# A change to a kernel

A Trainium2 kernel in Tile. Each change is traced through the code before it is run; then its result is given, and at the end why.

## The inputs

From the reference program:

~~~python
D_MODEL = 1024
BATCH = 1
SEQ = 256
DEPTH = 2
N_MIXERS = 2
N_ATTN_LAYERS = (DEPTH + 1) // 2
N_SSD_LAYERS = DEPTH // 2
MEM_LEN = 256
EPS = 1e-6
DA_HEAD_DIM = 64
DA_N_HEADS = D_MODEL // (2 * DA_HEAD_DIM)
DA_QK_WIDTH = DA_N_HEADS * 2 * DA_HEAD_DIM
DA_V_WIDTH = DA_N_HEADS * 2 * DA_HEAD_DIM
DA_IN_WIDTH = 2 * DA_QK_WIDTH + DA_V_WIDTH
Q_BLOCK = 128
ROPE_THETA = 10000.0
SSD_EXPAND = 2
SSD_D_INNER = SSD_EXPAND * D_MODEL
SSD_HEAD_DIM = 64
SSD_N_HEADS = SSD_D_INNER // SSD_HEAD_DIM
SSD_N_GROUPS = 8
SSD_HEADS_PER_GROUP = SSD_N_HEADS // SSD_N_GROUPS
SSD_D_STATE = 128
SSD_CONV_WIDTH = 4
SSD_CONV_DIM = SSD_D_INNER + 2 * SSD_N_GROUPS * SSD_D_STATE
SSD_IN_WIDTH = SSD_D_INNER + SSD_CONV_DIM + SSD_N_HEADS
SSD_CHUNK = 128
XA_N_HEADS = 4
XA_HEAD_DIM = D_MODEL // XA_N_HEADS
FFN_HIDDEN = 2816
kernel_name = "hybrid_diffattn_mamba2_macaron_memxattn"
~~~

The reference program's inputs, by name, type and shape:

~~~text
x: float32 [1, 256, 1024]
mem: float32 [1, 256, 1024]
positions: int32 [1, 256]
ffn1_norm: float32 [2, 1024]
ffn1_w_gate: float32 [2, 1024, 2816]
ffn1_w_up: float32 [2, 1024, 2816]
ffn1_w_down: float32 [2, 2816, 1024]
mix_norm: float32 [2, 1024]
da_w_in: float32 [1, 1024, 3072]
da_lambda_q1: float32 [1, 64]
da_lambda_k1: float32 [1, 64]
da_lambda_q2: float32 [1, 64]
da_lambda_k2: float32 [1, 64]
da_subln: float32 [1, 128]
da_w_out: float32 [1, 1024, 1024]
ssd_w_in: float32 [1, 1024, 6176]
ssd_conv_w: float32 [1, 4, 4096]
ssd_conv_b: float32 [1, 4096]
ssd_dt_bias: float32 [1, 32]
ssd_A_log: float32 [1, 32]
ssd_D: float32 [1, 32]
ssd_gnorm: float32 [1, 2048]
ssd_w_out: float32 [1, 2048, 1024]
xa_norm: float32 [2, 1024]
xa_mem_norm: float32 [2, 1024]
xa_w_q: float32 [2, 1024, 1024]
xa_w_kv: float32 [2, 1024, 2048]
xa_w_o: float32 [2, 1024, 1024]
ffn2_norm: float32 [2, 1024]
ffn2_w_gate: float32 [2, 1024, 2816]
ffn2_w_up: float32 [2, 1024, 2816]
ffn2_w_down: float32 [2, 2816, 1024]
final_norm: float32 [1024]
~~~

## The kernel

This version passes the check below. Parts that the changes do not touch are left out, as marked.

~~~python
from contextlib import ExitStack
import concourse.bass as bass
import concourse.tile as tile
from concourse import mybir
from concourse._compat import with_exitstack
F32 = mybir.dt.float32
F32R = mybir.dt.float32r
BF16 = mybir.dt.bfloat16
I32 = mybir.dt.int32
AF = mybir.ActivationFunctionType
ALU = mybir.AluOpType
AX = mybir.AxisListType
P = 128
S = 256
# ... lines 15 to 18 left out
EPS = 1e-6
AHEAD = 2
T = dict(gate=5.5, hid=3.0, turn=1.3, row=5.0, rot=5.5, probs=(1.0, 4.0, 7.0, 10.0), tp=8.5, heads=4.5, otp=6.5,
         xprobs=5.0, xtp=5.5, xo=3.0, evac=1.5)
TWO_PI = 6.283185307179586
C_ID, C_TRIU, C_MASK, C_INV, C_W = 0, 128, 256, 384, 416
# ... lines 25 to 30 left out
def _pieces(step):
# ... lines 32 to 36 left out
    for _ in range(3):
        c = Fraction(_b12(float(t)))
        out.append(float(c / Fraction(step)))
# ... lines 40 to 42 left out
def trunk(ctx, tc, a, out):
    nc = tc.nc
    const = ctx.enter_context(tc.tile_pool(name="const", bufs=1))
# ... lines 46 to 50 left out
    sm = ctx.enter_context(tc.tile_pool(name="sm", bufs=3))
# ... lines 52 to 59 left out
    def work(name, n=512, dt=F32):
        return wk.tile([P, n], dt, name=name, tag="v" if n <= 256 else "w")
    ident = const.tile([P, P], F32, name="ident")
    nc.scalar.dma_start(ident, a["cst"][:, C_ID:C_ID + P])
    rows0 = const.tile([KT + 1, P], F32, name="rows0")
    nc.scalar.dma_start(rows0, a["rows0"])
    h = [[const.tile([P, 512], F32, name=f"h{t}{c}") for c in range(2)] for t in range(2)]
# ... lines 67 to 72 left out
    cst = const.tile([P, C_W - P], F32, name="cst")
    triu = cst[:, C_TRIU - P:C_TRIU]
    neghalf = const.tile([P, 16], F32, name="neghalf")
    nc.gpsimd.memset(neghalf, -0.5)
    class Pipe:
# ... lines 78 to 80 left out
        def after(self, us, f):
            self.q.append((self.t + us, f))
# ... lines 83 to 89 left out
        def when(self, us, cond, f):
            self.after(us, lambda: f() if cond() else self.when(0.6, cond, f))
# ... lines 92 to 100 left out
    pipe = Pipe()
    units = []
    written = []
    class W:
        def __init__(self, src, k0, nk, c0, n):
            self.src, self.k0, self.nk, self.c0, self.n = src, k0, nk, c0, n
            self.t = None
        def load(self, k=None, nk=None):
# ... lines 109 to 116 left out
            nc.sync.dma_start(self.t[:, k:k + nk, :], self.src[r0:r0 + nk * P, self.c0:self.c0 + self.n]
                              .rearrange("(k p) c -> p k c", p=P))
    class Gran:
        def __init__(self, k0, nk, *parts, eng=None):
            self.k0, self.nk, self.parts, self.eng = k0, nk, parts, eng or nc.vector
            self.hi = None
        def split(self):
# ... lines 124 to 130 left out
            for w, c0, n in self.parts:
                w.load()
                src = w.t[:, self.k0 - w.k0:self.k0 - w.k0 + self.nk, c0:c0 + n]
                hv = self.hi[:, :, o:o + n]
                nc.scalar.copy(hv, src)
                self.eng.tensor_tensor(self.lo[:, :, o:o + n], src, hv.bitcast(F32), op=ALU.subtract)
# ... lines 137 to 143 left out
    def use(gr):
        for g in gr:
            ready(g.at + AHEAD + 1)
            yield g
    def run_units():
        for gs, _ in units:
            for g in gs:
                g.at = len(grans)
                grans.append(g)
# ... lines 153 to 168 left out
    def proj(kind, src, c0, ncol, norm, name, fins, eng=None):
        nk = 2048 // ncol
        ws = [W(src, k, nk, c0, ncol) for k in range(0, KT, nk)]
        for i, fin in enumerate(fins):
            def run(*gr, fin=fin):
                ps = v2(acc(name))
                for g in use(gr):
                    for k in range(g.nk):
                        kt = g.k0 + k
                        xh, xl = pipe.need(norm.x, kt)
                        for j in range(2):
                            js = slice(j * P, (j + 1) * P)
                            flags = (kt == 0 and j == 0, kt == KT - 1 and j == 1)
                            if kind == "a":
                                mm3(ps[:, j, :], g.hi[:, k, js], g.lo[:, k, js], xh, xl, *flags)
                            else:
                                mm3(ps[:, j, :], xh[:, js], xl[:, js], g.hi[:, k, :], g.lo[:, k, :], *flags)
                        pipe.pe(0.72)
                fin(ps)
            units.append(([Gran(k, 4, (ws[k // nk], 256 * i, 256), eng=eng if k and not i else None) for k in (0, 4)], run))
    def wide(parts, norm, name, fin, eng=None, single=False):
        ws = [[W(src, k, 4, c0, n) for k in range(0, KT, 4)] for src, c0, n in parts]
        def run(*gr):
            ps = [acc(name) for _ in range(2)]
            for g in use(gr):
                for k in range(g.nk):
                    kt = g.k0 + k
                    xh, xl = pipe.need(norm.x, kt)
                    if single and kt < 4:
                        for i, (l, r) in enumerate(((xh, g.hi), (xl, g.hi), (xh, g.lo))):
                            for t in range(2):
                                nc.tensor.matmul(ps[t], lhsT=l[:, t * P:(t + 1) * P], rhs=r[:, k, :],
                                                 start=kt == 0 and i == 0, stop=False)
                        pipe.pe(1.36)
                        continue
                    for t in range(2):
                        ts = slice(t * P, (t + 1) * P)
                        mm3(ps[t], xh[:, ts], xl[:, ts], g.hi[:, k, :], g.lo[:, k, :], kt == 0, kt == KT - 1)
                        pipe.pe(0.68)
            fin(ps)
        cut = [(k, 1) for k in range(KT)] if single else ((0, 2), (2, 2), (4, 2), (6, 2))
        units.append(([Gran(k, nk, *((w[k // 4], 0, n) for w, (_, _, n) in zip(ws, parts)),
                            eng=eng if k in ((3, 5) if single else (6,)) else None) for k, nk in cut], run))
    def out_b(src, nkt, lhs, fin, both=False):
        banks = [[], []]
        def run(*gr, half):
            if not banks[half]:
                banks[half] += [acc("out") for _ in range(2)]
            for g in use(gr):
                for k in range(g.nk):
                    kt = g.k0 + k
                    for t in range(2):
                        xh, xl = pipe.need(lhs, kt)
                        ts = slice(t * P, (t + 1) * P)
                        mm3(banks[half][t], xh[:, ts], xl[:, ts], g.hi[:, k, :], g.lo[:, k, :], kt == 0, kt == nkt - 1)
                        pipe.pe(0.68)
                    if kt == nkt - 1:
                        fin(half, banks[half])
        ks = range(0, nkt, 4)
        for half, k0 in ([(c, k) for k in ks for c in range(2)] if both else [(c, k) for c in range(2) for k in ks]):
            nk = min(4, nkt - k0)
            w = W(src, k0, nk, half * 512, 512)
            for k in range(k0, k0 + nk, 2):
                units.append(([Gran(k, 2, (w, 0, 512))], lambda *gr, half=half: run(*gr, half=half)))
    def split_act(dst_hi, dst_lo, src, scale):
        if not isinstance(src, (list, tuple)):
            dst_hi, dst_lo, src, scale = [dst_hi], [dst_lo], [src], [scale]
        for h_, s_, c_ in zip(dst_hi, src, scale):
# ... lines 237 to 245 stand in the diff
    class Norm:
        def __init__(self, gcol, first=False):
            self.g = gcol
            self.first = first
            self.src = h
            self.x = []
            self.ss = sm.tile([P, 16], F32, name="nss", tag="nss")
            self.n = 0
        def square(self, c):
            for t in range(2):
                junk = work("sq")
                nc.scalar.activation(junk, h[t][c], AF.Square, accum_out=self.ss[:, 2 * c + t:2 * c + t + 1])
            self.n += 1
            if self.n == 2:
                s = sm.tile([P, 16], F32, name="nsum", tag="nsum")
                nc.vector.tensor_tensor(s[:, 0:2], self.ss[:, 0:2], self.ss[:, 2:4], op=ALU.add)
                self.col = rpow(s[:, 0:2], 1.0 / D, 2, "rcol")
                if self.first:
                    pipe.after(1.5, self.scaled)
        def scaled(self):
            self.src = [[slot("hn") for _ in range(2)] for _ in range(2)]
            for c in range(2):
                for t in range(2):
                    nc.scalar.activation(self.src[t][c], h[t][c], AF.Copy, scale=self.col[:, t:t + 1])
                pipe.after(1.5 + 1.5 * c, lambda c=c: self.turn(c))
        def flip(self, c, i):
            ps = v2(small_ps("xt"))
            for j in range(2):
                f = (2 * i + j) * P
                for t in range(2):
                    nc.tensor.transpose(ps[:, j, t * P:(t + 1) * P], self.src[t][c][:, f:f + P], ident)
            return ps
        def put(self, k, *pss):
            x = [tuple(xp.tile([P, S], F32R, name=n, tag=n) for n in ("xh", "xl")) for _ in pss]
            split_act([xh for xh, _ in x], [xl for _, xl in x], pss, [self.g[:, k + j:k + j + 1] for j in range(len(pss))])
            self.x += x
        def turn(self, c):
            for i in range(2):
                ps = self.flip(c, i)
                self.put(4 * c + 2 * i, ps[:, 0, :], ps[:, 1, :])
        def add(self, c):
            def go():
# ... lines 288 to 291 left out
    def v2(t, j=2):
        return t.rearrange("p (j t) -> p j t", j=j)
    def upd(scale, norm):
        def fin(c, ps):
            for t in range(2):
                if scale == 1.0:
                    nc.vector.tensor_tensor(h[t][c], ps[t], h[t][c], op=ALU.add)
                else:
                    nc.vector.scalar_tensor_tensor(h[t][c], ps[t], scale, h[t][c], op0=ALU.mult, op1=ALU.add)
            norm.add(c)
        return fin
    cols0 = const.tile([P, KT + 1], F32, name="cols0")
    def begin(norm):
        nc.scalar.activation(lam, neghalf[:, 0:4], AF.Silu)
# ... lines 306 to 319 left out
        for i in range(2):
            ps = norm.flip(0, i)
            for j in range(2):
                k = 2 * i + j
                norm.put(k, ps[:, j, :])
# ... lines 325 to 327 left out
        def second():
            a = [norm.flip(1, i) for i in range(2)]
            for k in (4, 5, 6, 7):
                norm.put(k, a[k // 2 - 2][:, k % 2, :])
# ... lines 332 to 334 left out
        pipe.after(9.5, lambda: [norm.square(c) for c in range(2)])
        pipe.after(8.0, load_params)
    first_norm = nrm = Norm(cols0)
    pos_i = const.tile([P, 2], I32, name="pos")
    rows12 = slot("rows12")[:, :2 * P].rearrange("p (i c) -> p i c", i=2)
    rowpos = {nm: r for nm, r, _ in _rows()}
    vec = const.tile([P, 96], F32, name="vec")
    dtb, alog, dsk = vec[:, 0:32], vec[:, 32:64], vec[:, 64:96]
# ... lines 343 to 346 left out
    memt = [const.tile([P, S], F32, name=f"mem{j}") for j in range(KT)]
    mcol = const.tile([P, 16], F32, name="mcol")
    mnat = [[None, None], [None, None]]
    cols1 = const.tile([P, P], F32, name="cols1")
    cols2 = const.tile([P, P], F32, name="cols2")
    cossin = const.tile([P, 4, 32], F32, name="cossin")
    cos, sin = cossin[:, 0:2, :], cossin[:, 2:4, :]
    lam = const.tile([P, 4], F32, name="lam")
    mask_bf = const.tile([P, 3 * P], BF16, name="mask_bf")
    id_bf = const.tile([P, P], BF16, name="id_bf")
# ... lines 357 to 365 left out
    def param_cols():
        for src, dst in ((rows12[:, 0, :], cols1), (rows12[:, 1, :], cols2)):
            ps = small_ps("pcol")
            nc.tensor.transpose(ps[:, :P], src, ident)
            nc.vector.tensor_copy(dst, ps[:, :P])
# ... lines 371 to 381 left out
    def mem_prep():
        mss = sm.tile([P, 16], F32, name="mss", tag="mss", bufs=1)
        for t in range(2):
            for c in range(2):
                junk = work("junkm", 512)
                nc.scalar.activation(junk, mnat[t][c], AF.Square, accum_out=mss[:, 2 * c + t:2 * c + t + 1])
        nc.vector.tensor_tensor(mss[:, 4:6], mss[:, 0:2], mss[:, 2:4], op=ALU.add)
        nc.vector.tensor_scalar(mcol[:, 2:4], mss[:, 4:6], 1.0 / D, EPS, op0=ALU.mult, op1=ALU.add)
        nc.gpsimd.tensor_tensor(mcol[:, 0:2], mcol[:, 2:4], neghalf[:, 0:2], op=ALU.pow)
        for t in range(2):
            for c in range(2):
                nc.scalar.activation(mnat[t][c], mnat[t][c], AF.Copy, scale=mcol[:, t:t + 1])
        def turn(j):
# ... lines 395 to 397 left out
            nc.scalar.copy(memt[j], ps[:, :S])
        for j in range(KT):
            pipe.after(6.0 + 1.0 * j, lambda j=j: turn(j))
    def lam_col():
        pr = work("lampr", 128).rearrange("p (c d) -> p c d", c=2)
        l4 = lqk.rearrange("p (c t) d -> p c t d", t=2)
        tc.keep_in_program_order(nc.vector.tensor_tensor(pr, l4[:, :, 0, :], l4[:, :, 1, :], op=ALU.mult))
        nc.vector.tensor_reduce(lam[:, 0:2], pr, axis=AX.X, op=ALU.add)
# ... lines 406 to 409 left out
    def rope_tables():
        def work(name, n):
            return sm.tile([P, 64], F32, name=name, tag=name, bufs=2)
        ang = work("ang", S)
# ... lines 414 to 419 left out
        tot = work("tot", S)
        rest = ang
        first = True
        for step in (2.0 ** 19, 2.0 ** 7, 2.0 ** -5):
            big = 1.5 * 2.0 ** 23 * step
            part = work("part", S)
            v.tensor_scalar(part, rest, big, big, op0=ALU.add, op1=ALU.subtract)
            nr = work("nrest", S)
# ... lines 428 to 430 left out
            f = work("frac", S)
            k = work("whole", S)
            v.tensor_scalar(f, part, c1, None, op0=ALU.mult)
            v.tensor_scalar(k, f, 12582912.0, 12582912.0, op0=ALU.add, op1=ALU.subtract)
            v.tensor_tensor(f, f, k, op=ALU.subtract)
            v.scalar_tensor_tensor(f, part, c2, f, op0=ALU.mult, op1=ALU.add)
            if first:
                v.scalar_tensor_tensor(tot, part, c3, f, op0=ALU.mult, op1=ALU.add)
                first = False
            else:
                v.scalar_tensor_tensor(f, part, c3, f, op0=ALU.mult, op1=ALU.add)
                v.tensor_tensor(tot, tot, f, op=ALU.add)
        v.scalar_tensor_tensor(tot, rest, 1.0 / TWO_PI, tot, op0=ALU.mult, op1=ALU.add)
        k = work("whole2", S)
        v.tensor_scalar(k, tot, 12582912.0, 12582912.0, op0=ALU.add, op1=ALU.subtract)
        v.tensor_tensor(tot, tot, k, op=ALU.subtract)
        neg = work("neg", S)
        v.scalar_tensor_tensor(neg, tot, -1.0, tot, op0=ALU.mult, op1=ALU.max)
        v.tensor_scalar(neg, neg, -1.0, 0.25, op0=ALU.mult, op1=ALU.add)
        v.tensor_scalar(tot, tot, TWO_PI, 3.1415925, op0=ALU.mult, op1=ALU.min)
        v.tensor_scalar(tot, tot, -3.1415925, None, op0=ALU.max)
        nc.scalar.activation(cos.rearrange("p t f -> p (t f)"), neg, AF.Sin, scale=TWO_PI)
        nc.scalar.activation(sin.rearrange("p t f -> p (t f)"), tot, AF.Sin)
    def ffn_hidden(nm, l, norm, extra=None):
        hid = []
        box = {}
        def gated(c, ps, n):
            def run():
                box[c] = [work("gs") for _ in range(2)]
                for t in range(2):
                    nc.scalar.activation(box[c][t][:, :n], ps[t][:, :n], AF.Silu, scale=norm.col[:, t:t + 1])
# ... lines 462 to 469 left out
        def up_fin(c, o=0, n=512):
            def fin(ps):
# ... lines 472 to 474 left out
                for t in range(2):
                    nc.vector.scalar_tensor_tensor(us[t][:, :n], ps[t][:, o:o + n], norm.col[:, t:t + 1], us[t][:, :n],
# ... lines 477 to 482 left out
        def turn(us, n):
            for i in range(0, n // P, 2):
                tp = v2(small_ps("htp"))
# ... lines 486 to 488 left out
                hi = v2(slot("hid_hi", F32R))
                lo = v2(slot("hid_lo", F32R))
                nc.scalar.copy(hi, tp)
                nc.vector.tensor_tensor(lo, tp, hi.bitcast(F32), op=ALU.subtract)
                for j in range(2):
                    hid.append((hi[:, j, :], lo[:, j, :]))
        wg, wu = a[nm + "_w_gate"][l], a[nm + "_w_up"][l]
        first = {} if units else dict(single=True, eng=nc.gpsimd)
        for c in range(HID // 512):
            wide([(wg, c * 512, 512)], norm, "gate", gate_fin(c), **first)
            first = {}
            wide([(wu, c * 512, 512)], norm, "up", up_fin(c))
        c = HID // 512
        wide([(wg, c * 512, 256), (wu, c * 512, 256)], norm, "gateup", up_fin(c, 256, 256))
        return hid
    def ffn(nm, l, norm, nxt, extra=None):
        hid = ffn_hidden(nm, l, norm, extra)
        out_b(a[nm + "_w_down"][l], NHT, hid, upd(0.5, nxt))
    def diff_attention(norm, nxt, kv):
        w_in = a["da_w_in"][0]
# ... lines 509 to 513 left out
        def tables():
            t = const.tile([P, 6, 32], F32, name="cossinr")
            for i in range(2):
                nc.vector.tensor_scalar(t[:, i, :], cos[:, i, :], norm.col[:, i:i + 1], None, op0=ALU.mult)
                nc.vector.tensor_scalar(t[:, 2 + i, :], sin[:, i, :], norm.col[:, i:i + 1], None, op0=ALU.mult)
            nc.vector.tensor_scalar(t[:, 4:6, :], t[:, 2:4, :], -1.0, None, op0=ALU.mult)
            tab["t"] = t
        def rope(ps, key):
            b4 = [P, 8, 2, 32]
            r = "p (h x f) -> p h x f"
            rot = []
            for t in range(2):
# ... lines 526 to 528 left out
                nc.vector.tensor_tensor(t1.rearrange(r, x=2, f=32), x, c.unsqueeze(1).unsqueeze(1).broadcast_to(b4), op=ALU.mult)
                o = t2.rearrange(r, x=2, f=32)
                b3 = [P, 8, 32]
                nc.vector.tensor_tensor(o[:, :, 0, :], x[:, :, 1, :], n.unsqueeze(1).broadcast_to(b3), op=ALU.mult)
                nc.vector.tensor_tensor(o[:, :, 1, :], x[:, :, 0, :], s.unsqueeze(1).broadcast_to(b3), op=ALU.mult)
                nc.gpsimd.tensor_tensor(t1, t1, t2, op=ALU.add)
                rot.append(t1)
            def turn():
                for i in range(2):
                    tp = v2(small_ps("qkt"))
# ... lines 539 to 542 left out
                    q = v2(slot("qk"))
                    nc.scalar.copy(q, tp)
# ... lines 545 to 559 left out
        def probs(c, j):
# ... lines 561 to 571 left out
            for b in range(2):
# ... lines 573 to 576 left out
                p = work("p", 384)
                nc.scalar.activation(p[:, 0:128], s[:, 0:128], AF.Exp, scale=0.125,
                                     bias=st[:, 4 + 2 * b:5 + 2 * b], accum_out=st[:, 8 + 2 * b:9 + 2 * b])
                nc.scalar.activation(p[:, 128:384], s[:, 128:384], AF.Exp, scale=0.125,
                                     bias=st[:, 5 + 2 * b:6 + 2 * b], accum_out=st[:, 9 + 2 * b:10 + 2 * b])
                ps.append(p)
            nc.vector.reciprocal(st[:, 12:16], st[:, 8:12])
            nc.vector.tensor_scalar(st[:, 14:16], st[:, 14:16], nlam, None, op0=ALU.mult)
            for qb, sl in ((0, slice(0, 128)), (1, slice(128, 384))):
                nc.vector.tensor_scalar(ps[0][:, sl], ps[0][:, sl], st[:, 12 + qb:13 + qb], None, op0=ALU.mult)
                nc.vector.scalar_tensor_tensor(ps[0][:, sl], ps[1][:, sl], st[:, 14 + qb:15 + qb], ps[0][:, sl],
                                               op0=ALU.mult, op1=ALU.add)
            def turn():
# ... lines 590 to 592 left out
                at = slot("at")[:, :384]
                nc.scalar.copy(at, tp[:, 0:384])
                ats[2 * c + j] = at
            pipe.after(T["tp"], turn)
        def v_fin(c0):
            def fin(pv):
                for c in range(c0, c0 + 2):
                    v = v2(slot("v"))
                    cs = slice((c - c0) * 256, (c - c0 + 1) * 256)
                    for t in range(2):
                        nc.scalar.activation(v[:, t, :], pv[t][:, cs], AF.Copy, scale=norm.col[:, t:t + 1])
                    pipe.when(T["heads"] + 1.5 * (c - c0), lambda c=c: {2 * c, 2 * c + 1} <= ats.keys(), lambda c=c, v=v: heads(c, v))
# ... lines 605 to 607 left out
        def heads(c, v):
            po = acc("po").rearrange("p (j q e) -> p j q e", j=2, q=2)
            for j in range(2):
                at = ats[2 * c + j]
                vs = v[:, :, j * P:(j + 1) * P]
                nc.tensor.matmul(po[:, j, 0, :], lhsT=at[:, 0:128], rhs=vs[:, 0, :], start=j == 0, stop=False)
                nc.tensor.matmul(po[:, j, 1, :], lhsT=at[:, 128:256], rhs=vs[:, 0, :], start=False, stop=False)
                nc.tensor.matmul(po[:, j, 1, :], lhsT=at[:, 256:384], rhs=vs[:, 1, :], start=False, stop=j == 1)
            ss = sm.tile([P, 16], F32, name="ss", tag="ss")
            pof = po.rearrange("p j q e -> p (j q) e")
            for i in range(4):
                junk = work("junk", S)
                nc.scalar.activation(junk[:, :P], pof[:, i, :], AF.Square, accum_out=ss[:, i:i + 1])
            rc = rpow(ss[:, 0:4], 1.0 / P, 4, "orc")
            on = work("on").rearrange("p (i e) -> p i e", i=4)
            nc.vector.tensor_tensor(on, pof, rc[:, 0:4].unsqueeze(2).broadcast_to([P, 4, P]), op=ALU.mult)
            def turn():
# ... lines 625 to 630 left out
                for j in range(2):
                    ot[2 * c + j] = (hi[:, j * S:(j + 1) * S], lo[:, j * S:(j + 1) * S])
            pipe.after(T["otp"], turn)
        for c in range(2):
            wide([(w_in, c * 512, 512)], norm, "q", proj_fin(("q", c)))
            wide([(w_in, 1024 + c * 512, 512)], norm, "k", proj_fin(("k", c)))
        for c in range(2):
            wide([(w_in, 2048 + c * 512, 512)], norm, "v", v_fin(2 * c))
        kv.k_units(kv.k_split, cs=(0,))
        out_b(a["da_w_out"][0], KT, ot, upd(1.0, nxt), both=True)
    def split2(src, name):
        hi = v2(slot(name + "_hi", F32R))
        lo = v2(slot(name + "_lo", F32R))
        nc.scalar.copy(hi, src)
        nc.vector.tensor_tensor(lo, src, hi.bitcast(F32), op=ALU.subtract)
        return hi, lo
    class MemKV:
# ... lines 648 to 655 left out
        def prep(self):
            self.x.clear()
            for j in range(KT):
                if j % 2 == 0:
                    mh, ml = slot("mh", F32R), slot("ml", F32R)
                xh, xl = (m[:, j % 2 * S:(j % 2 + 1) * S] for m in (mh, ml))
                split_act(xh, xl, memt[j], self.g[:, j:j + 1])
                self.x.append((xh, xl))
        def k_units(self, then=None, cs=(0, 2)):
            def fin(c):
                def run(ps):
# ... lines 667 to 670 left out
                    k = v2(slot("mk"))
                    pipe.after(T["evac"], lambda: nc.scalar.copy(k, ps))
                    self.k[c] = k
                return run
            for c in cs:
                proj("a", a["xa_w_kv"][self.l], c * 256, 512, self, "mk", [fin(c), fin(c + 1)])
    def cross_attention(l, norm, kv, nxt):
# ... lines 678 to 680 left out
        def q_fin(c):
            def fin(ps):
# ... lines 683 to 686 left out
                if not sq:
                    sq.append(sm.tile([P, 16], F32, name="xsq", tag="xsq", bufs=2))
                    nc.vector.tensor_scalar(sq[0][:, 0:2], norm.col[:, 0:2], 0.0625, None, op0=ALU.mult)
# ... lines 690 to 692 left out
        def probs(c, q):
            sc = v2(acc("xs"))
# ... lines 695 to 702 left out
            p = v2(work("xp"))
            for qb in range(2):
                nc.scalar.activation(p[:, qb, :], sc[:, qb, :], AF.Exp, scale=sq[0][:, qb:qb + 1],
                                     bias=st[:, 2 + qb:3 + qb], accum_out=st[:, 4 + qb:5 + qb])
# ... lines 707 to 709 left out
            def turn():
                tp = v2(small_ps("xtp"))
                for m in range(2):
                    for qb in range(2):
                        nc.tensor.transpose(tp[:, m, qb * P:(qb + 1) * P], p[:, qb, m * P:(m + 1) * P], ident)
                pts[c] = split2(tp, "xpt")
            pipe.after(T["xtp"], turn)
        def v_fin(c0):
            def fin(ps):
                vs = {c: (v2(slot("mv_hi", F32R)), v2(slot("mv_lo", F32R))) for c in (c0, c0 + 1)}
                def part(c, t):
                    return ps[t][:, (c - c0) * 256:(c - c0 + 1) * 256]
                for t in range(2):
                    for c in vs:
                        nc.scalar.copy(vs[c][0][:, t, :], part(c, t))
                    for c in vs:
                        nc.vector.tensor_tensor(vs[c][1][:, t, :], part(c, t), vs[c][0][:, t, :].bitcast(F32), op=ALU.subtract)
                for c, (vh, vl) in vs.items():
                    pipe.when(T["xo"] + 1.0 * (c - c0), lambda c=c: c in pts, head(c, vh, vl))
            return fin
        def head(c, vh, vl):
            def run():
                po = v2(acc("xo"))
                for e in range(2):
                    for m in range(2):
                        es = slice(e * P, (e + 1) * P)
                        mm3(po[:, e, :], vh[:, m, es], vl[:, m, es], pts[c][0][:, m, :], pts[c][1][:, m, :],
                            e == 0 and m == 0, e == 1 and m == 1)
                hi, lo = split2(po, "xo")
                for e in range(2):
                    ot[2 * c + e] = (hi[:, e, :], lo[:, e, :])
            return run
        if l == 0:
            kv.k_units(kv.k_split, cs=(2,))
        for c in (0, 2):
            proj("a", a["xa_w_q"][l], c * 256, 512, norm, "xq", [q_fin(c), q_fin(c + 1)])
        for c in (0, 2):
            wide([(a["xa_w_kv"][l], 1024 + c * 256, 512)], kv, "mv", v_fin(c))
        out_b(a["xa_w_o"][l], KT, ot, upd(1.0, nxt), both=True)
    def ssd(norm, nxt, kv):
        w_in = a["ssd_w_in"][0]
        gn = cols1[:, rowpos["ssd_gnorm"]:rowpos["ssd_gnorm"] + 16]
        cb_ = cols1[:, rowpos["ssd_conv_b"]:rowpos["ssd_conv_b"] + 32]
        d32 = [P, 2, 32]
        dt = const.tile(d32, F32, name="dt")
        av = const.tile(d32, F32, name="av")
# ... lines 756 to 761 stand in the diff
        yt = [None] * 16
        S_ = [{} for _ in range(8)]
        evac = T["evac"]
        def z0_dt_unit():
            w, w2 = W(w_in, 0, KT, 0, 256), W(w_in, 0, KT, 6144, 32)
            def run(*gr):
                ps = [acc("zdt")[:, :288] for _ in range(2)]
                for g in use(gr):
                    for k in range(g.nk):
                        kt = g.k0 + k
                        for t in range(2):
                            xh, xl = pipe.need(norm.x, kt)
                            mm3(ps[t], xh[:, t * P:(t + 1) * P], xl[:, t * P:(t + 1) * P],
                                g.hi[:, k, :], g.lo[:, k, :], kt == 0, kt == KT - 1)
                            pipe.pe(0.4)
                def then():
                    zs0 = v2(slot("zs"))
                    for t in range(2):
                        nc.scalar.copy(zs0[:, t, :], ps[t][:, 0:256])
                    held.append(zs0)
                    dt_steps([p[:, 256:288] for p in ps])
                pipe.after(evac, then)
            units.append(([Gran(k, n, (w, 0, 256), (w2, 0, 32)) for k, n in ((0, 3), (3, 3), (6, 2))], run))
        def dt_steps(pd):
            xd = const.tile(d32, F32, name="dtx")
            u = const.tile(d32, F32, name="dtu")
            s = const.tile(d32, F32, name="dts")
            s2 = const.tile(d32, F32, name="dts2")
            nega = const.tile([P, 32], F32, name="nega")
            for t in range(2):
                v.tensor_tensor(xd[:, t, :], pd[t], dtb, op=ALU.add)
            v.scalar_tensor_tensor(u, xd, -1.0, xd, op0=ALU.mult, op1=ALU.min)
            nc.scalar.activation(nega, alog, AF.Exp)
            def second():
                nc.scalar.activation(u, u, AF.Exp)
                pipe.after(1.0, third)
            def third():
                v.tensor_scalar(s, u, 2.0, None, op0=ALU.add)
                v.reciprocal(s, s)
                v.tensor_tensor(s, s, u, op=ALU.mult)
                v.tensor_tensor(s2, s, s, op=ALU.mult)
                v.tensor_scalar(dt, s2, 2.0 / 17, None, op0=ALU.mult)
                for c in (15, 13, 11, 9, 7, 5, 3):
                    v.scalar_tensor_tensor(dt, dt, 2.0 / c, s2, op0=ALU.add, op1=ALU.mult)
# ... lines 806 to 811 stand in the diff
            pa = small_ps("acs")
            nc.tensor.matmul(pa[:, 0:64], lhsT=triu, rhs=av.rearrange("p t h -> p (t h)"), start=True, stop=False)
            nc.tensor.matmul(pa[:, 64:96], lhsT=triu[:, P - 1:P].broadcast_to([P, P]), rhs=av[:, 0, :],
                             start=False, stop=True)
            pt = small_ps("acst")
            for c in range(2):
                nc.tensor.matmul(pt[0:32, c * P:(c + 1) * P], lhsT=av[:, c, :], rhs=triu, start=c == 0, stop=c == 1)
            def out_of_psum():
                acst = const.tile([32, 2, P], F32, name="acst")
                v.tensor_copy(acst, pt[0:32, 0:2 * P].rearrange("p (c l) -> p c l", c=2))
                v.tensor_copy(acs, pa[:, 0:64].rearrange("p (t h) -> p t h", t=2))
                v.tensor_tensor(dte, pa[:, 64:96], acs[:, 0, :], op=ALU.subtract)
                scr = dram.tile([32, 2, P], F32, name="scr")
                nc.sync.dma_start(scr, acst)
                def exps():
                    nc.scalar.activation(eacs, acs[:, 1, :], AF.Exp)
                    nc.scalar.activation(dte, dte, AF.Exp)
                pipe.after(1.5, exps)
                def spread(g):
                    for c in range(2):
# ... lines 832 to 842 stand in the diff
            for r in range(4):
# ... lines 844 to 849 stand in the diff
            o = v2(slot(name))
            def tap(k, j):
# ... lines 852 to 858 stand in the diff
                for k in (2, 1, 0):
# ... lines 860 to 871 stand in the diff
            return t.unsqueeze(2).broadcast_to([P, 4, 64])
# ... lines 873 to 884 stand in the diff
            hs = slice(4 * g, 4 * g + 4)
            s = S_[g]
            def xs_fin(ps):
# ... lines 888 to 903 stand in the diff
                for c in range(2):
                    cs = slice(c * P, (c + 1) * P)
# ... lines 906 to 914 stand in the diff
            def turn_x():
                tx = v2(small_ps("tx"))
                for t in range(2):
                    for j in range(2):
                        nc.tensor.transpose(tx[:, t, j * P:(j + 1) * P], s["xs"][:, j, t * P:(t + 1) * P], ident)
                def go():
                    xn = v2(slot("xn"))
                    nc.scalar.copy(xn, tx)
                    xd = v2(slot("xd"))
                    r24 = "p t (r e) -> p t r e"
                    bh = [P, 2, 4, 64]
                    nc.gpsimd.tensor_tensor(xd.rearrange(r24, r=4), xn.rearrange(r24, r=4),
                                            dt[:, :, hs].unsqueeze(3).broadcast_to(bh), op=ALU.mult)
# ... lines 928 to 936 stand in the diff
                nc.tensor.matmul(pst, lhsT=s["bn"], rhs=s["xe"], start=True, stop=True)
                py = v2(acc("py"))
                for c in range(2):
                    for r in range(4):
                        e = slice(r * 64, (r + 1) * 64)
                        nc.tensor.matmul(py[:, c, e], lhsT=E[g, c][:, r, :], rhs=s["xd"][:, c, e],
                                         start=c == 0 and r == 0, stop=c == 1 and r == 3)
                def go():
                    s["st"] = work("state", S)
                    nc.scalar.copy(s["st"], pst)
                    s["y"] = v2(slot("y"))
                    v.tensor_tensor(s["y"], py, s["xn"], op=ALU.add)
                    pipe.when(2.5, lambda: "zs" in s, state)
                pipe.after(evac, go)
            def state():
                pof = small_ps("pof")[:, :S]
                nc.tensor.matmul(pof, lhsT=s["c"][:, P:2 * P], rhs=s["st"], start=True, stop=True)
                y = s["y"]
                ss = sm.tile([P, 16], F32, name="yss", tag="ss")
# ... lines 956 to 962 stand in the diff
                    for t in range(2):
                        junk = work("junk", S)
                        nc.scalar.activation(junk, y[:, t, :], AF.Square, accum_out=ss[:, t:t + 1])
                def scale():
                    for t in range(2):
# ... lines 968 to 974 stand in the diff
                ty = v2(small_ps("ty"))
                for j in range(2):
                    for t in range(2):
                        nc.tensor.transpose(ty[:, j, t * P:(t + 1) * P], s["y"][:, t, j * P:(j + 1) * P], ident)
                def go():
                    hi = v2(slot("y_hi", F32R))
                    lo = v2(slot("y_lo", F32R))
                    js = range(2)
                    split_act([hi[:, j, :] for j in js], [lo[:, j, :] for j in js], [ty[:, j, :] for j in js],
                              [gn[:, 2 * g + j:2 * g + j + 1] for j in js])
                    for j in js:
                        yt[2 * g + j] = (hi[:, j, :], lo[:, j, :])
                pipe.after(0.7, go)
            crosses[g] = cross
            return xs_fin, z_fin
        written.append(len(units))
        kv.k_units(cs=(0,))
        z0_dt_unit()
        kv.k_units(cs=(2,))
        for i in range(4):
# ... lines 995 to 1006 stand in the diff
        y = h
        fn = []
        fss = sm.tile([P, 16], F32, name="fss", tag="fss", bufs=1)
        def final_gain():
            for c in range(2):
                fn.append(slot("fn"))
                nc.gpsimd.dma_start(fn[c], a["vec"][352 + c * 512:352 + (c + 1) * 512].partition_broadcast(P))
        hid = ffn_hidden("ffn2", 1, norm, {4: final_gain})
        def mms(o, t, g, k, cs, kt, stop):
            xh, xl = pipe.need(hid, kt)
            ts = slice(t * P, (t + 1) * P)
            mm3(o, xh[:, ts], xl[:, ts], g.hi[:, k, cs], g.lo[:, k, cs], kt == 0, stop)
            pipe.pe(0.68 * (cs.stop - cs.start) / 512)
        def evac(o, t, q):
            yv = y[t][q // 2][:, q % 2 * 256:q % 2 * 256 + 256]
            nc.vector.scalar_tensor_tensor(yv, o, 0.5, yv, op0=ALU.mult, op1=ALU.add)
            junk = work("junk", S)
            nc.vector.scalar_tensor_tensor(junk, yv, 1.0, yv, op0=ALU.mult, op1=ALU.mult,
                                           accum_out=fss[:, 4 * t + q:4 * t + q + 1])
            if q == 2:
                nc.vector.tensor_reduce(fss[:, 8 + t:9 + t], fss[:, 4 * t:4 * t + 3], axis=AX.X, op=ALU.add)
                nc.vector.tensor_scalar(fss[:, 8 + t:9 + t], fss[:, 8 + t:9 + t], 1.0 / D, EPS,
                                        op0=ALU.mult, op1=ALU.add)
            rc = fss[:, 12 + t:13 + t]
            if q == 3:
                nc.vector.scalar_tensor_tensor(fss[:, 10 + t:11 + t], fss[:, 4 * t + 3:4 * t + 4], 1.0 / D,
                                               fss[:, 8 + t:9 + t], op0=ALU.mult, op1=ALU.add)
                nc.gpsimd.tensor_tensor(rc, fss[:, 10 + t:11 + t], neghalf[:, 0:1], op=ALU.pow)
            gain = fn[q // 2][:, q % 2 * 256:q % 2 * 256 + 256]
            if q < 3:
                nc.vector.tensor_tensor(yv, yv, gain, op=ALU.mult)
                return
            cols = out[0, t * P:(t + 1) * P, :].rearrange("p (q c) -> p q c", q=4)
            quarter = [y[t][i // 2][:, i % 2 * 256:i % 2 * 256 + 256] for i in range(4)]
            nc.vector.scalar_tensor_tensor(yv, yv, rc, gain, op0=ALU.mult, op1=ALU.mult)
            nc.sync.dma_start(cols[:, 3, :], yv)
            for i in (0, 1):
                nc.scalar.activation(quarter[i], quarter[i], AF.Copy, scale=rc)
                nc.scalar.dma_start(cols[:, i, :], quarter[i])
            nc.vector.tensor_scalar(quarter[2], quarter[2], rc, None, op0=ALU.mult)
            nc.sync.dma_start(cols[:, 2, :], quarter[2])
        for half in range(2):
            banks = {}
            def run(*gr, half=half, banks=banks):
                ready(gr[-1].at + AHEAD)
                last_ = gr[-1].k0 + gr[-1].nk == NHT
                keys = [(0, 0, 512)] + ([(1, 0, 256), (1, 256, 512)] if half else [(1, 0, 512)])
                for t, c0, c1 in keys:
# ... lines 1055 to 1061 left out
                    if last_:
                        for q in range((c1 - c0) // 256):
                            evac(b[:, q * 256:(q + 1) * 256], t, 2 * half + c0 // 256 + q)
            cuts = [4, 4, 4, 4, 6] if half else [4, 4, 4, 4, 4, 2]
            k0 = 0
            for nk in cuts:
                ws = {k: W(a["ffn2_w_down"][1], k, min(4, k0 + nk - k), half * 512, 512) for k in range(k0, k0 + nk, 4)}
                units.append(([Gran(k, 2, (ws[k0 + (k - k0) // 4 * 4], 0, 512)) for k in range(k0, k0 + nk, 2)], run))
# ... lines 1070 to 1087 left out
def _rows():
    out, r = [], 0
    for nm, n in (("ffn1_norm", 16), ("mix_norm", 16), ("xa_norm", 16), ("xa_mem_norm", 16), ("ffn2_norm", 16),
                  ("ssd_gnorm", 16), ("ssd_conv_b", 32), ("ssd_conv_w", 128)):
        out.append((nm, r, n))
# ... lines 1093 to 1115 left out
def kernel(**inputs):
# ... lines 1117 to 1123 left out
    out = nc.dram_tensor("out_0_dram", (1, S, D), F32, kind="ExternalOutput").ap()
# ... lines 1125 to 1128 left out
~~~

## The check

Each version is built for the chip and then run in the instruction-level simulator with its race detector on. The run must end, and the outputs must be finite and agree with the reference within bounds. A version can fail by a data race, a semaphore race, a deadlock, NaN or inf, wrong values, a read of memory that it has not written, or a refusal by the build. The simulator fills memory that was never written with NaN and refuses most reads of bytes that still belong to an earlier tile. Tile gives a tile its slot at its first write; tiles of one tag take their slots in the order in which the code first writes them, while other ready work may be reordered; a deadlock over slots is found when the kernel is built.

## Change 1, to the kernel above

~~~diff
--- before.py
+++ after.py
@@ -237,9 +237,9 @@
             nc.scalar.activation(h_, s_, AF.Copy, scale=c_)
         for h_, l_, s_, c_ in zip(dst_hi, dst_lo, src, scale):
             nc.vector.scalar_tensor_tensor(l_, s_, c_, h_.bitcast(F32), op0=ALU.mult, op1=ALU.subtract)
-    def rpow(src, scale, n, name):
+    def rpow(src, scale, n, name, eps=EPS):
         m = sm.tile([P, 16], F32, name="msq", tag="msq")
-        nc.vector.tensor_scalar(m[:, :n], src, scale, EPS, op0=ALU.mult, op1=ALU.add)
+        nc.vector.tensor_scalar(m[:, :n], src, scale, eps, op0=ALU.mult, op1=ALU.add)
         c = sm.tile([P, 16], F32, name=name, tag=name)
         nc.gpsimd.tensor_tensor(c[:, :n], m[:, :n], neghalf[:, :n], op=ALU.pow)
         return c
@@ -756,6 +756,7 @@
         acs = const.tile(d32, F32, name="acs")
         eacs = const.tile([P, 32], F32, name="eacs")
         dte = const.tile([P, 32], F32, name="dte")
+        dskh = const.tile([P, 32], F32, name="dskh")
         E = {}
         held = []
         v = nc.vector
@@ -806,6 +807,8 @@
                 v.scalar_tensor_tensor(dt, dt, 2.0, s, op0=ALU.add, op1=ALU.mult)
                 v.scalar_tensor_tensor(dt, xd, 0.0, dt, op0=ALU.max, op1=ALU.add)
                 v.scalar_tensor_tensor(av, dt, -1.0, nega.unsqueeze(1).broadcast_to(d32), op0=ALU.mult, op1=ALU.mult)
+                v.tensor_scalar(dt, dt, 0.5, None, op0=ALU.mult)
+                v.tensor_scalar(dskh, dsk, 0.5, None, op0=ALU.mult)
                 pipe.after(5.0, sums)
             pipe.after(1.0, second)
         def sums():
@@ -832,11 +835,11 @@
                         E[g, c] = slot("E").rearrange("p (r l) -> p r l", r=4)
                         nc.sync.dma_start(E[g, c], scr[4 * g:4 * g + 4, c, :].partition_broadcast(P))
                 for g in range(8):
-                    pipe.after(0.5 if g < 4 else 24.0 + 7.0 * (g - 4), lambda g=g: spread(g))
+                    at = (9.0, 36.0, 47.0, 64.5, 80.5, 98.0, 114.0, 120.0)[g]
+                    pipe.after(max(0.5, at - 16.0), lambda g=g: spread(g))
                     for c in range(2):
-                        i = 2 * g + c
-                        pipe.after(6.0 + 1.3 * i if g < 4 else 33.0 + 4.0 * (i - 8), lambda g=g, c=c: decay(g, c))
-                    pipe.after((14.0, 16.0, 33.5, 36.0, 67.5, 70.0, 72.5, 75.0)[g], lambda g=g: decay2(g))
+                        pipe.after(max(6.0, at - 4.5) + 1.5 * c, lambda g=g, c=c: decay(g, c))
+                    pipe.after(at, lambda g=g: decay2(g))
             pipe.after(0.7, out_of_psum)
         def decay(g, c):
             e = E[g, c]
@@ -844,6 +847,7 @@
                 i = 4 * g + r
                 nc.scalar.activation(e[:, r, :], e[:, r, :], AF.Relu, scale=-1.0, bias=acs[:, c, i:i + 1])
         def decay2(g):
+            print("decay2", g, pipe.t)
             for c in range(2):
                 nc.scalar.activation(E[g, c], E[g, c], AF.Exp, scale=-1.0)
         def conv(ps, ch, name, wait):
@@ -852,7 +856,8 @@
                 return cols2[:, k * 32 + ch[j]:k * 32 + ch[j] + 1]
             def taps():
                 for j in range(2):
-                    nc.scalar.activation(o[:, j, :], ps[:, j, :], AF.Copy, scale=tap(3, j))
+                    nc.scalar.activation(o[:, j, :], ps[:, j, :], AF.Identity, scale=tap(3, j),
+                                         bias=cb_[:, ch[j]:ch[j] + 1])
                 for j in range(2):
                     pipe.after(1.5 * j, lambda j=j: others(j))
             def others(j):
@@ -860,12 +865,20 @@
                     d = 3 - k
                     v.scalar_tensor_tensor(o[:, j, d:], ps[:, j, :S - d], tap(k, j), o[:, j, d:],
                                            op0=ALU.mult, op1=ALU.add)
-            def silu():
-                for j in range(2):
-                    nc.scalar.activation(o[:, j, :], o[:, j, :], AF.Silu, bias=cb_[:, ch[j]:ch[j] + 1])
             pipe.after(evac, taps)
-            pipe.after(wait, silu)
+            pipe.after(wait, lambda: silu2(o, o, o, v))
             return o
+        def silu2(dst, src, keep, eng):
+            th = work("th")
+            if isinstance(src, list):
+                for t in range(2):
+                    nc.scalar.activation(th[:, t * S:(t + 1) * S], src[t], AF.Tanh, scale=0.5)
+                for t in range(2):
+                    v.scalar_tensor_tensor(dst[:, t, :], th[:, t * S:(t + 1) * S], 1.0, src[t], op0=ALU.add, op1=ALU.mult)
+            else:
+                th = v2(th)
+                nc.scalar.activation(th, src, AF.Tanh, scale=0.5)
+                eng.scalar_tensor_tensor(dst, th, 1.0, keep, op0=ALU.add, op1=ALU.mult)
         def r4(t):
             return t.rearrange("p (r e) -> p r e", r=4)
         def b4(t):
@@ -873,12 +886,12 @@
         def bc_fin(i, which):
             def fin(ps):
                 ch = (16 if which == "b" else 24) + 2 * i
-                t = conv(ps, (ch, ch + 1), which, 12.3 if which == "b" else 6.7)
+                t = conv(ps, (ch, ch + 1), which, 6.5)
                 for j in range(2):
                     g = 2 * i + j
                     S_[g][which] = t[:, j, :]
                     if which == "c":
-                        pipe.after(10.0 + 2.5 * j, crosses[g])
+                        pipe.after(10.0 + (6.0 if i == 3 else 18.0) * j, crosses[g])
             return fin
         crosses = {}
         def group(g):
@@ -888,16 +901,16 @@
                 s["xs"] = conv(ps, (2 * g, 2 * g + 1), "xs", 6.5)
                 if g == 0:
                     s["zs"] = held.pop()
-                    pipe.after(6.5, lambda: nc.scalar.activation(s["zs"], s["zs"], AF.Silu))
+                    pipe.after(1.0, lambda: silu2(s["zs"], s["zs"], s["zs"], v))
                 pipe.after(9.5, turn_x)
             def z_fin(ps):
                 zs = v2(slot("zs"))
                 def go():
-                    for t in range(2):
-                        nc.scalar.activation(zs[:, t, :], ps[t], AF.Silu)
+                    silu2(zs, ps, None, v)
                     s["zs"] = zs
                 pipe.after(evac, go)
             def cross():
+                print("cross", g, pipe.t)
                 tb = small_ps("tb")
                 nc.tensor.transpose(tb[:, 0:P], s["b"][:, 0:P], ident)
                 pcb = small_ps("pcb").rearrange("p (c l) -> p c l", l=P)
@@ -906,9 +919,10 @@
                     nc.tensor.matmul(pcb[:, c, :], lhsT=s["b"][:, cs], rhs=s["c"][:, cs], start=c == 0, stop=c == 1)
                 def go():
                     s["bn"] = work("bn", P)
-                    nc.scalar.copy(s["bn"], tb[:, 0:P])
+                    nc.scalar.mul(s["bn"], tb[:, 0:P], 0.5)
                     cbm = work("cbm", S).rearrange("p (c l) -> p c l", c=2)
-                    v.tensor_tensor(cbm, pcb[:, 0:2, :], triu.unsqueeze(1).broadcast_to([P, 2, P]), op=ALU.mult)
+                    v.scalar_tensor_tensor(cbm, pcb[:, 0:2, :], 0.25, triu.unsqueeze(1).broadcast_to([P, 2, P]),
+                                           op0=ALU.mult, op1=ALU.mult)
                     for c in range(2):
                         v.tensor_tensor(E[g, c], E[g, c], cbm[:, c, :].unsqueeze(1).broadcast_to([P, 4, P]), op=ALU.mult)
                 pipe.after(evac, go)
@@ -928,9 +942,9 @@
                     xe = work("xe", S)
                     nc.gpsimd.tensor_tensor(r4(xe), r4(xd[:, 0, :]), b4(dte[:, hs]), op=ALU.mult)
                     nc.gpsimd.tensor_tensor(xn.rearrange(r24, r=4), xn.rearrange(r24, r=4),
-                                            dsk[:, hs].unsqueeze(1).unsqueeze(3).broadcast_to(bh), op=ALU.mult)
+                                            dskh[:, hs].unsqueeze(1).unsqueeze(3).broadcast_to(bh), op=ALU.mult)
                     s.update(xn=xn, xd=xd, xe=xe)
-                    pipe.after(8.5, inner)
+                    pipe.when(8.5, lambda: "bn" in s, inner)
                 pipe.after(evac, go)
             def inner():
                 pst = small_ps("pst")[:, :S]
@@ -956,7 +970,7 @@
                 rc = []
                 def gate():
                     yo = work("yo", S)
-                    v.tensor_tensor(r4(yo), r4(pof), b4(eacs[:, hs]), op=ALU.mult)
+                    v.scalar_tensor_tensor(r4(yo), r4(pof), 0.5, b4(eacs[:, hs]), op0=ALU.mult, op1=ALU.mult)
                     v.tensor_tensor(y[:, 1, :], y[:, 1, :], yo, op=ALU.add)
                     v.tensor_tensor(y, y, s["zs"], op=ALU.mult)
                 def square():
@@ -968,7 +982,7 @@
                         nc.scalar.activation(y[:, t, :], y[:, t, :], AF.Copy, scale=rc[0][:, t:t + 1])
                 pipe.after(evac, gate)
                 pipe.after(evac + 4.5, square)
-                pipe.after(evac + 7.0, lambda: rc.append(rpow(ss[:, 0:2], 1.0 / 256, 2, "yrc")))
+                pipe.after(evac + 7.0, lambda: rc.append(rpow(ss[:, 0:2], 1.0 / 256, 2, "yrc", 4 * EPS)))
                 pipe.after(evac + 10.0, scale)
                 pipe.after(evac + 13.0, turn_y)
             def turn_y():
@@ -995,12 +1009,18 @@
             fx, fz = zip(group(2 * i), group(2 * i + 1))
             proj("a", w_in, 4096 + 256 * i, 256, norm, "b", [bc_fin(i, "b")])
             proj("a", w_in, 5120 + 256 * i, 256, norm, "c", [bc_fin(i, "c")])
-            proj("a", w_in, 2048 + 512 * i, 512, norm, "xs", fx)
+            def xs(j):
+                proj("a", w_in, 2048 + 512 * i + 256 * j, 256, norm, "xs", [fx[j]])
+            xs(0)
+            if i == 3:
+                xs(1)
             if i == 0:
                 proj("b", w_in, 256, 256, norm, "z", [lambda ps, f=fz[1]: f([ps[:, t, :] for t in range(2)])])
             else:
                 wide([(w_in, 512 * i, 512)], norm, "z",
                      lambda ps, fz=fz: [f([p[:, j * 256:(j + 1) * 256] for p in ps]) for j, f in enumerate(fz)])
+            if i < 3:
+                xs(1)
         out_b(a["ssd_w_out"][0], 16, yt, upd(1.0, nxt), both=True)
         written.append(len(units))
     def last(norm):
~~~

### Trace

**Step 1. The diff, hunk by hunk.**
- `rpow` gains `eps=EPS`; tiles `msq` and `rcol` keep shapes and tags.
- `dskh`: a new const tile [P, 32], 128 bytes per partition.
- `third`: after `av`, `dt` is halved in place and `dskh` is written from `dsk`.
- `out_of_psum`: new times for `spread`, `decay`, `decay2`; same E slots and `scr`.
- `decay2` and `cross`: a `print` each.
- `taps`: Copy becomes Identity with bias `cb_`. The `silu` function is replaced by `silu2`, with a new `work("th")` of 512 columns, tag "w".
- `bc_fin`: wait 6.5 for both kinds; the second cross moves to +28, or +16 for i == 3.
- `xs_fin` and `z_fin`: `silu2` on `zs`.
- `cross` go: `bn` times 0.5, `cbm` times 0.25.
- `turn_x`: `dskh` for `dsk`; `inner` now waits for "bn".
- `state`: `yo` times 0.5, eps `4 * EPS`.
- Unit loop: the 512-column xs projection becomes two of 256, the second placed after z when i < 3.

**Step 2. Do the factors cancel?** `silu2` forms (tanh(x/2) + 1)·x, which is 2·silu(x). So b, c, xs and zs are all doubled.
- `xd` = 2x · dt/2, the right value.
- `xn` = 2x · dsk/2, right.
- `bn` = 2b · 0.5 = b, so the state product `pst` is right.
- `cbm` = 2b · 2c · 0.25, right.
- `pof` uses 2c, and `yo` multiplies it by 0.5, right.
- `y` times `zs` is doubled. Its mean square is four times as large, `4 * EPS` matches, and the reciprocal root is half; `scale` removes the factor exactly.

No printed consumer of these four is left without its factor.

**Step 3. Does halving `dt` spoil `av` or the sums?** `av` is computed from `dt` on the line before the halving, on the same engine, and Tile orders the write after that read. `sums` reads only `av`. The other printed reader of `dt` is `turn_x`, which wants the half. `dskh` is written in `third`, far ahead of the first `turn_x` (timed below), and its source `dsk` is a slice of `vec`.

**Step 4. Is adding the bias early the same convolution?** `taps` writes all of `o[:, j, :]` as tap3·ps + bias. `others` then adds into `o[:, j, d:]`, and `silu2` takes the sum. The bias enters once, since the old biased activation is gone. Index `ch[j]` reaches 31, inside the 32 columns of `cb_`. `others` falls at 1.5 and 3.0 after the fin, plus rounding by pe steps below 1 each; `silu2` is at 6.5, later. For "b" the wait drops from 12.3 to 6.5, still after the last tap.

**Step 5. Are the new operands legal?** In the list branch `th` is [P, 512]; halves of 256 match `src[t]` and `dst[:, t, :]`. `scalar_tensor_tensor` has `th` in SBUF and `src[t]` in PSUM. The Trainium skill's PSUM page warns that a second PSUM input on VectorE reads as zeros; here there is one. `cbm` has `pcb` in PSUM with `triu` in SBUF, and `yo` has `pof` in PSUM with `eacs` in SBUF, again one each. In the other branch `dst` and `keep` are the same access pattern, fully coincident, so no shifted overlap arises. Both callers of `z_fin` pass Python lists, so `isinstance(src, list)` picks the right branch; `held.pop()` gives a tile view and goes the other way.

Does Tanh reach a wrong table? The skill's ScalarE page puts tanh in the exp set and says loads are placed by the compiler; the cost is time only.

**Step 6. Does `decay2` precede `cross` for every group?** This matters: if the `cbm` multiply came first, Exp would be taken of the product, or `E[g, c]` would be missing. Put time 0 at the end of `z0_dt_unit`. `out_of_psum` then runs at 1.5 + 1.0 + 1.0 + 5.0 + 0.7 = 9.2. A 256-column proj advances 8 × 0.72 = 5.76; a wide unit advances 16 × 0.68 = 10.88; `k_units(cs=(2,))` takes 11.52.

- i = 0: b ends 17.3, c 23.0, xs0 28.8, z 34.6, xs1 40.3.
- i = 1: c 51.8, xs0 57.6, z 68.5, xs1 74.2.
- i = 2: c 85.8, xs0 91.5, z 102.4, xs1 108.2.
- i = 3: c 119.7, xs 125.4 and 131.2, z 142.1.

Cross (c + 10, then the +18 or +6 offset): 33.0, 51.0, 61.8, 79.8, 95.8, 113.8, 129.7, 135.7.
`decay2` (9.2 + at): 18.2, 45.2, 56.2, 73.7, 89.7, 107.2, 123.2, 129.2.

Every group has a margin of at least 5.6, and the multiply comes 1.5 later still. The body of `Pipe` is left out, so other advances of `t` are unseen; the margins are nearly uniform, which suits a schedule set from the two prints.

**Step 7. Order inside the decay chain.** For g = 0: spread 0.5, decay 6.0 and 7.5, `decay2` 9. For g = 3: 48.5, 60 and 61.5, 64.5. For g = 7: 104, 115.5 and 117, 120. `E[g, c]` exists before `decay` each time, and Tile orders the DMA with its reader.

**Step 8. Does `inner` find `bn` and the multiplied E?** `inner` is due at the xs end + 19.5: g0 48.3 against `bn` at 34.5; g1 59.8 against 52.5; g7 150.7 against 137.2. The added `pipe.when` guards it anyway, and `bn` is set in the same `go` that multiplies E, so both are issued together. `state` still waits for "zs"; for g6 `zs` is issued at about 143.6, before `state`.

**Step 9. Can slots deadlock?** E slots were taken for g ≥ 4 at 24 to 45 and held to the end; now they are taken at 64.5 to 104, so fewer live at once: about four groups. Pressure falls. `th` in tag "w" is freed after one vector step. `bn` lives at most about 14, no longer than before. Buffer counts are in left-out lines, so this stays a residual risk.

**Step 10. The split xs units.** `nk = 2048 // 256 = 8`, so there is one W of [8, 256], the same bytes as [4, 512]; `ws[k // nk]` is `ws[0]`. Columns 2048 + 512i + 256j reach 4096 at the top and touch neither b nor z. `fx[j]` is bound at the call. PSUM per fin is one `acc`, as before.

**Step 11. Weighing.** The scale algebra is complete, operands are legal and issue order holds. The riskiest new access is the `cbm` multiply into `E[g, c]` at the retimed crosses; `pipe.after(at, lambda g=g: decay2(g))` closes it with at least 5.6 to spare. Slot pressure, with hidden counts, is the remaining doubt. The forecast is a pass; the prints report times and leave results alone.

Verdict before the run: it passes the check (chance of passing: 83 in 100).

### Result

The version passed the check.

## Why change 1 passed

A near version produced NaN or inf:

~~~text
NonfiniteError: dt.float32@E_8163_set:[[512, 128], [1, 512]]_acted has 191 nonfinite elements, 0.29144287109375%
~~~

From that version to this one:

~~~diff
--- before.py
+++ after.py
@@ -836,9 +836,9 @@
                         nc.sync.dma_start(E[g, c], scr[4 * g:4 * g + 4, c, :].partition_broadcast(P))
                 for g in range(8):
-                    at = 45.0 * (g // 2) + (0.0, 6.0 if g == 7 else 20.0)[g % 2]
-                    pipe.after(max(0.5, at - 18.0), lambda g=g: spread(g))
+                    at = (9.0, 36.0, 47.0, 64.5, 80.5, 98.0, 114.0, 120.0)[g]
+                    pipe.after(max(0.5, at - 16.0), lambda g=g: spread(g))
                     for c in range(2):
-                        pipe.after(max(6.0, at - 6.0) + 1.5 * c, lambda g=g, c=c: decay(g, c))
-                    pipe.after(max(9.0, at - 2.0), lambda g=g: decay2(g))
+                        pipe.after(max(6.0, at - 4.5) + 1.5 * c, lambda g=g, c=c: decay(g, c))
+                    pipe.after(at, lambda g=g: decay2(g))
             pipe.after(0.7, out_of_psum)
         def decay(g, c):
~~~

Tile keeps dependent accesses to one tile in the order in which the code issues them, so `E[g, c]` is right only if `decay2(g)` (Exp, `scale=-1.0`) is issued before the `cbm` multiply in `cross`'s `go`. No `pipe.when` enforces that; only the table ending in `pipe.after(at, lambda g=g: decay2(g))` does. From the printed delays, with 0 at the end of `z0_dt_unit`, `decay2` falls at 18.2, 45.2, 56.2, 73.7, 89.7, 107.2, 123.2, 129.2. The multiplies fall 1.5 after the crosses, at 34.5, 52.5, 63.3, 81.3, 97.3, 115.3, 131.2, 137.2.

The near version's table puts `decay2` at 97.2, 117.2, 142.2, 148.2 for groups 4 to 7. By these times groups 5 to 7 come after their multiply; group 4's two times lie only 0.1 apart (97.2 against 97.3), and with the rounding by pe steps it comes after its multiply too. For group 4 the Relu stage (93.2, 94.7 by the printed delays) is done, and for group 5 that of c = 0, so Exp is taken of minus a decay times a signed `cbm`, which can overflow. Groups 6 and 7 are multiplied before their Relu, which leaves Exp at most 1: wrong but finite.

The message fits: 191 of 128 × 512 elements is 0.29144 %, a whole E tile written by an activation. Group 4 or 5 is likely; the message names none. The rule comes from the code and the message. The scale factors also cancel: `zs` leaves y doubled, and `4 * EPS` with the norm removes it.

The trace in hindsight. The forecast was right. Step 6 decided it: it named the Exp-before-multiply order and computed every time, and its figures recount correctly, smallest margin 5.6.

Three false details. Step 6, "the margins are nearly uniform": group 0 has 14.8 against 5.6 to 6.6 for the others. Step 9, "about four groups": from the printed times E groups overlap by at most three. Step 9, "freed after one vector step": in the list branch of `silu2` two vector steps read `th`.

Step 9 left buffer counts to omitted lines, and step 6 relied on the omitted `Pipe` body. The pass settles both for the build and simulator: no slot deadlock, and the order held. A chip run is not run.

To carry over. When a retimed schedule orders two in-place updates of one tile only by delays, compute the issue time of both for every group, the last ones above all, and check that the nonlinear step comes before the multiply.
